# A change to a kernel

A Trainium2 kernel in Tile. Each change is traced through the code before it is run; then its result is given, and at the end why.

## The inputs

From the reference program:

~~~python
D_MODEL = 1024
BATCH = 1
SEQ = 256
DEPTH = 2
CHUNK = 64
EPS = 1e-6
GM_WIDTH = 1024
GM_GROUPS = 4
GM_BLOCK = 128
MLA_HEADS = 8
MLA_NOPE = 128
MLA_ROPE = 64
MLA_VDIM = 128
MLA_QK_DIM = MLA_NOPE + MLA_ROPE
MLA_Q_RANK = 384
MLA_KV_RANK = 256
MLA_WIDTH = MLA_HEADS * MLA_VDIM
ROPE_THETA = 10000.0
Q_BLOCK = 128
LRU_WIDTH = 1280
LRU_BLOCKS = 16
LRU_BW = LRU_WIDTH // LRU_BLOCKS
LRU_C = 8.0
CONV_W = 4
IN_SIZES = (GM_WIDTH, GM_WIDTH, GM_WIDTH, MLA_Q_RANK, MLA_KV_RANK, MLA_ROPE, MLA_WIDTH,
            LRU_WIDTH, LRU_WIDTH, D_MODEL, D_MODEL, D_MODEL)
N_IN = sum(IN_SIZES)
kernel_name = "hybrid_gmlp_mla_rglru_chunk_causal"
_drawn_inputs = setup_inputs
def setup_inputs(seed: int = 0) -> dict:
    key = jax.random.key(seed)
    ks = iter(jax.random.split(key, 32))
    L, D = DEPTH, D_MODEL
    def nrm(shape, scale):
        return jax.random.normal(next(ks), shape, jnp.float32) * scale
    def gain(shape):
        return 1.0 + nrm(shape, 0.02)
    a_init = jax.random.uniform(next(ks), (L, LRU_WIDTH), jnp.float32, 0.9, 0.999)
    s = a_init ** (1.0 / LRU_C)
    lam = jnp.log(s) - jnp.log1p(-s)
    return {
        "x": nrm((BATCH, SEQ, D), 1.0),
        "pre_norm_g": gain((L, D)),
        "w_in": nrm((L, D, N_IN), D ** -0.5),
        "gm_ln_g": gain((L, GM_WIDTH)),
        "gm_ln_b": nrm((L, GM_WIDTH), 0.02),
        "gm_ws": nrm((L, GM_GROUPS, GM_BLOCK, GM_BLOCK), GM_BLOCK ** -0.5),
        "gm_bs": 1.0 + nrm((L, GM_GROUPS, GM_BLOCK), 0.02),
        "mla_q_norm_g": gain((L, MLA_Q_RANK)),
        "mla_w_uq": nrm((L, MLA_Q_RANK, MLA_HEADS * MLA_QK_DIM), MLA_Q_RANK ** -0.5),
        "mla_kv_norm_g": gain((L, MLA_KV_RANK)),
        "mla_w_ukv": nrm((L, MLA_KV_RANK, MLA_HEADS * (MLA_NOPE + MLA_VDIM)), MLA_KV_RANK ** -0.5),
        "lru_conv_w": nrm((L, CONV_W, LRU_WIDTH), CONV_W ** -0.5),
        "lru_conv_b": nrm((L, LRU_WIDTH), 0.01),
        "lru_w_a": nrm((L, LRU_BLOCKS, LRU_BW, LRU_BW), LRU_BW ** -0.5),
        "lru_b_a": nrm((L, LRU_WIDTH), 0.01),
        "lru_w_x": nrm((L, LRU_BLOCKS, LRU_BW, LRU_BW), LRU_BW ** -0.5),
        "lru_b_x": nrm((L, LRU_WIDTH), 0.01),
        "lru_lambda": lam,
        "w_proj_a": nrm((L, GM_WIDTH, D), GM_WIDTH ** -0.5),
        "w_proj_b": nrm((L, MLA_WIDTH, D), MLA_WIDTH ** -0.5),
        "w_proj_c": nrm((L, LRU_WIDTH, D), LRU_WIDTH ** -0.5),
        "w_out": nrm((L, D, D), D ** -0.5),
        "post_norm_g": gain((L, D)),
    }
def setup_inputs(seed=0):
    import zlib
    import numpy as np
    out = dict(_drawn_inputs(seed))
    spreads = {}
    factors = {'gm_ln_g': 4.635,
     'gm_ln_b': 4.27,
     'gm_bs': 4.147,
     'mla_q_norm_g': 8.0,
     'mla_kv_norm_g': 8.0,
     'lru_b_a': 64.0,
     'lru_b_x': 64.0,
     'post_norm_g': 2.696,
     'lru_conv_b': 3.193}
    for name, (base, spread) in spreads.items():
        noise = np.random.default_rng([zlib.crc32(name.encode()), seed]).standard_normal(out[name].shape)
        drawn = base * np.exp(spread * noise) if base else spread * noise
        out[name] = __import__('jax').numpy.asarray(drawn.astype(out[name].dtype))
    for name, factor in factors.items():
        out[name] = (out[name] * factor).astype(out[name].dtype)
    return out
~~~

## The kernel

This version passes the check below. Parts that the changes do not touch are left out, as marked.

~~~python
from contextlib import ExitStack
import concourse.bass as bass
from concourse import mybir
from concourse._compat import with_exitstack
from concourse.masks import make_identity
F32 = mybir.dt.float32
F32R = mybir.dt.float32r
AF = mybir.ActivationFunctionType
ALU = mybir.AluOpType
AX = mybir.AxisListType
P = 128
L = 2
D = 1024
S = 256
NT = 2
EPS = 1e-6
KT = D // P
CW = 256
C_U, C_V, C_ZA, C_CQ, C_ZB, C_XC, C_ZC, C_GA, C_GB, C_GC = (
    0, 1024, 2048, 3072, 3776, 4800, 6080, 7360, 8384, 9408,
)
COLS = {"u": C_U, "v": C_V, "za": C_ZA, "zb": C_ZB, "xc": C_XC, "zc": C_ZC, "ga": C_GA, "gb": C_GB, "gc": C_GC}
QR, KVR = 384, 256
H, HN, HR, HV = 8, 128, 64, 128
W = 1280
NB, BW = 16, 80
GT = 5
CWID = 4
R_Q, R_KV, R_LG, R_LB, R_CW, R_CB, R_LAM, R_BA, R_BX, R_N = 0, 3, 5, 13, 21, 61, 71, 81, 97, 113
GB8, K1 = 8, 48
K2 = BW - K1
W2 = GB8 * BW
SLOT_W = 1296
ORDER = (
    ("wl", 0), ("xc", 0), ("turn", 0), ("xc", 1), ("conv", 0), ("uq", 0), ("conv", 1), ("xc", 2), ("ukv", 0),
    ("conv", 2), ("ukv", 1), ("decay", 0), ("ws", 0), ("xc", 3), ("uq", 1), ("attend", 0), ("shift", 0),
    ("uq", 2), ("v", 0),
    ("attend", 1), ("xc", 4), ("conv", 3), ("v", 1), ("conv", 4), ("uq", 3), ("attend", 2), ("split", 0),
    ("v", 2), ("v", 3), ("attend", 3), ("split", 1), ("norm", 0), ("u", 0), ("attend", 4),
    ("za", 0), ("u", 1), ("za", 1), ("attend", 5), ("u", 2), ("stack", 0), ("za", 2), ("u", 3), ("za", 3),
    ("la", 0), ("lx", 0), ("ga", 0), ("pa", 0), ("in", 0), ("stack", 1), ("ga", 1), ("r1", 0), ("pa", 1), ("la", 1), ("r2", 0),
    ("r3", 0), ("ga", 2), ("pa", 2), ("zb", 0), ("lx", 1), ("ga", 3), ("zb", 1), ("gb", 0), ("zb", 2), ("in", 1),
    ("zb", 3), ("r1", 1), ("pa", 3), ("pb", 0), ("r2", 1), ("gb", 1), ("pb", 1), ("r3", 1), ("zc", 0),
    ("gb", 2), ("pb", 2), ("zc", 1), ("zc", 2), ("zc", 3), ("zc", 4), ("gc", 0), ("pc", 0), ("gc", 1),
    ("gc", 2), ("pc", 1), ("gc", 3), ("pc", 2), ("rows", 0), ("pc", 3), ("gb", 3), ("pb", 3),
)
LATE = {"ga": 1, "gb": 1, "lx": 1, "pa": 1, "ukv": 1, "uq": 3, "v": 1, "xc": 1}
class Chunk:
    def __init__(self, kt, cols, src=None, lru=None, kind=None):
        self.kt, self.cols, self.src, self.lru, self.kind = kt, cols, src, lru, kind
    def part(self, which, k, c0, c1):
        if self.kind == "halves":
            return which[k // 4][:, k % 4, c0:c1]
        return which[:, k, c0:c1]
    def h(self, k, c0, c1):
        return self.part(self.hi, k, c0, c1)
    def l(self, k, c0, c1):
        return self.part(self.lo, k, c0, c1)
@with_exitstack
def tile_trunk(ctx: ExitStack, tc, I, out):
    nc = tc.nc
    const = ctx.enter_context(tc.tile_pool(name="const", bufs=1))
    wp = ctx.enter_context(tc.tile_pool(name="wp", bufs=1))
    sp = ctx.enter_context(tc.tile_pool(name="sp", bufs=16))
    tp = ctx.enter_context(tc.tile_pool(name="tp", bufs=1))
    sm = ctx.enter_context(tc.tile_pool(name="sm", bufs=2))
    dp = ctx.enter_context(tc.tile_pool(name="dp", bufs=1, space=bass.MemoryType.DRAM))
    psm = ctx.enter_context(tc.tile_pool(name="psm", bufs=1, space=bass.MemoryType.PSUM))
    n_ = [0]
    def nm(s):
        n_[0] += 1
        return f"{s}_{n_[0]}"
    def slot(s, shape, dt=F32):
        n = 1
        for v in shape:
            n *= v
        t = sp.tile([P, SLOT_W], dt, tag="slot", name=nm(s))
        v = t[:, :n]
        if len(shape) == 2:
            v = v.rearrange("p (a b) -> p a b", b=shape[1])
        return v
    def ring(pool, s, n, shape, dt=F32):
        bufs = [pool.tile(shape, dt, tag=f"{s}{i}", name=f"{s}{i}") for i in range(n)]
        turn = [0]
        def take(_=None):
            turn[0] += 1
            return bufs[(turn[0] - 1) % n]
        return take
    tmp = ring(tp, "t", 8, [P, 512])
    bank = ring(psm, "mm", 5, [P, 512])
    aux = ring(psm, "aux", 3, [P, 512])
    raw_ = ring(wp, "raw", 3, [P, 2048])
    pairs = [
        tuple(wp.tile([P, 2048], F32R, tag=f"{s}{i}", name=f"{s}{i}") for s in ("whi", "wlo")) for i in range(3)
    ]
    def small(s, n=1):
        return sm.tile([P, 16], F32, tag=s, name=nm(s))[:, :n]
    def f(x):
        return x.bitcast(F32)
    def v2(x, b):
        return x.rearrange("p (a b) -> p a b", b=b)
    mm = nc.tensor.matmul
    act = nc.scalar.activation
    V = nc.vector
    G = nc.gpsimd
    chunks = []
    def win(l, c0):
        return lambda: I["w_in"][l, :, c0 : c0 + CW].rearrange("(k p) c -> p k c", p=P)
    def proj(name, l, r0, nk, c0, n):
        return lambda: I[name][l, r0 : r0 + nk * P, c0 : c0 + n].rearrange("(k p) c -> p k c", p=P)
    ids = {}
    def add(key, c):
        ids[key] = len(chunks)
        chunks.append(c)
    for l in range(L):
        for j in range(4):
            c0, n = ((C_CQ, QR), (C_CQ + QR, KVR + HR))[j // 2]
            kind = "slot" if l and j == 3 else None
            add((l, "c", j), Chunk(4, n, proj("w_in", l, j % 2 * 4 * P, 4, c0, n), kind=kind))
        for key, j in ORDER:
            if key in COLS:
                c = Chunk(KT, CW, win(l, COLS[key] + j * CW))
            elif key == "uq":
                c = Chunk(3, 384, proj("mla_w_uq", l, 0, 3, j * 384, 384), kind="heads")
            elif key == "ukv":
                c = Chunk(2, 1024, proj("mla_w_ukv", l, 0, 2, j * 1024, 1024))
            elif key in ("la", "lx"):
                c = Chunk(GB8, 2 * BW, lru=("lru_w_" + key[1], l, j))
            elif key in ("pa", "pb", "pc"):
                c = Chunk(KT, CW, proj("w_proj_" + key[1], l, 0, KT, j * CW, CW))
            else:
                continue
            add((l, key, j), c)
            if key == "pc" and j % 2 == 0:
                add((l, "pd", j // 2), Chunk(2, 512, proj("w_proj_c", l, D, 2, j * CW, 512), kind="slot"))
        for j in (0, 2, 1, 3):
            add((l, "o", j), Chunk(KT, CW, proj("w_out", l, 0, KT, j * CW, CW), kind="halves" if j == 3 else None))
    state = {"dma": 0, "split": 0, "halves": False}
    def load(c, parts=1, mid=None):
        n = c.kt * c.cols
        c.raw = raw_()
        if c.lru is None:
            raw, src, m = v2(c.raw[:, :n], c.cols), c.src(), c.kt // parts
            for i in range(parts):
                nc.sync.dma_start(raw[:, i * m : (i + 1) * m], src[:, i * m : (i + 1) * m])
                if i == 0 and mid:
                    mid()
            return
        name, l, g = c.lru
        w = I[name][l, g * GB8 : (g + 1) * GB8].rearrange("b r c -> r b c")
        r1, r2 = (v2(c.raw[:, i * W2 : (i + 1) * W2], BW) for i in range(2))
        nc.sync.dma_start(r1[:BW], w)
        nc.sync.dma_start(r1[BW:], w[:K1])
        nc.sync.dma_start(r2[64 : BW + K2], w[64 - K2 :])
    def split(c, parts=1, mid=None):
        n = c.kt * c.cols
        if c.kind == "halves":
            c.hi, c.lo = [], []
            for i in range(2):
                src = v2(c.raw[:, i * 1024 : (i + 1) * 1024], CW)
                hi, lo = slot("whs", (4, CW), F32R), slot("wls", (4, CW), F32R)
                act(hi, src, AF.Copy)
                V.tensor_tensor(lo, src, f(hi), ALU.subtract)
                c.hi.append(hi)
                c.lo.append(lo)
            return
        if c.kind == "slot":
            hi, lo = slot("whs", (n,), F32R), slot("wls", (n,), F32R)
        else:
            c.pair = pairs.pop(0)
            hi, lo = c.pair
        c.hi, c.lo = v2(hi[:, :n], c.cols), v2(lo[:, :n], c.cols)
        if c.kind == "heads":
            raw = c.raw[:, :n].rearrange("p (k h r) -> p k h r", h=2, r=HN + HR)
            for a, b, o in ((0, HN, 0), (HN, HN + HR, 2 * HN)):
                w = b - a
                src = raw[:, :, :, a:b]
                h4, l4 = (v[:, :, o : o + 2 * w].rearrange("p k (h r) -> p k h r", r=w) for v in (c.hi, c.lo))
                act(h4, src, AF.Copy)
                V.tensor_tensor(l4, src, f(h4), ALU.subtract)
            return
        if c.lru:
            raw, r2 = c.raw[:, :W2], c.raw[64 : BW + K2, W2 : 2 * W2]
            act(hi[:, :W2], raw, AF.Copy)
            act(lo[64 : BW + K2, :W2], r2, AF.Copy)
            V.tensor_tensor(lo[:BW, :W2], raw[:BW], f(hi[:BW, :W2]), ALU.subtract)
            return
        for i in range(parts):
            w = slice(i * n // parts, (i + 1) * n // parts)
            act(hi[:, w], c.raw[:, w], AF.Copy)
            V.tensor_tensor(lo[:, w], c.raw[:, w], f(hi[:, w]), ALU.subtract)
            if i == 0 and mid:
                mid()
    def loads_to(i):
        while state["dma"] <= min(i, len(chunks) - 1):
            load(chunks[state["dma"]])
            state["dma"] += 1
    def pump(most=3, **how):
        while state["split"] < len(chunks) and most:
            c = chunks[state["split"]]
            if c.kind == "halves":
                if not state["halves"]:
                    return
            elif c.kind != "slot" and not pairs:
                return
            split(c, **how)
            how.pop("mid", None)
            state["split"] += 1
            most -= 1
            loads_to(state["split"] + 2)
    def get(*key):
        assert ids[key] < state["split"], key
        return chunks[ids[key]]
    def done(c, **how):
        pairs.append(c.pair)
        pump(**how)
    def fin(c, key, stage, **how):
        if LATE.get(key, 0) == stage:
            done(c, **how)
    def mm3(ps, lh, ll, rh, rl, start, stop):
        mm(ps, lh, rh, start=start, stop=False)
        mm(ps, lh, rl, start=False, stop=False)
        mm(ps, ll, rh, start=False, stop=stop)
    ident = const.tile([P, P], F32, name="ident")
    ones = const.tile([P, P], F32, name="ones")
    mhalf = const.tile([P, 2], F32, name="mhalf")
    cosT = const.tile([P, S], F32, name="cosT")
    sinT = const.tile([P, S], F32, name="sinT")
    cosK = const.tile([P, NT, 64], F32, name="cosK")
    sinK = const.tile([P, NT, 64], F32, name="sinK")
    krt = [const.tile([P, S], F32, name=f"krt{i}") for i in range(2)]
    hT = [const.tile([P, NT, KT, P], F32R, name=f"hT{i}") for i in range(2)]
    X = const.tile([P, NT, D], F32, name="X")
    def layer_consts(l, rows):
        G.memset(rows[64:R_N], 0.0)
        for name, r0, n in (
            ("mla_q_norm_g", R_Q, 3), ("mla_kv_norm_g", R_KV, 2), ("gm_ln_g", R_LG, 8), ("gm_ln_b", R_LB, 8),
            ("lru_conv_b", R_CB, 10), ("lru_lambda", R_LAM, 10),
        ):
            nc.sync.dma_start(rows[r0 : r0 + n], I[name][l].rearrange("(t p) -> t p", p=P))
        nc.sync.dma_start(rows[R_CW : R_CW + 40], I["lru_conv_w"][l].rearrange("w (t p) -> (w t) p", p=P))
        for name, r0 in (("lru_b_a", R_BA), ("lru_b_x", R_BX)):
            nc.sync.dma_start(rows[r0 : r0 + NB, :BW], I[name][l].rearrange("(b p) -> b p", p=BW))
        return {"rows": rows}
    def layer_gate_load(l, c):
        wsn = v2(tmp(), P)
        nc.sync.dma_start(wsn, I["gm_ws"][l].rearrange("g i j -> i g j"))
        bsb = const.tile([P, 512], F32, tag="bsb", name=nm("bsb"))
        nc.sync.dma_start(bsb, I["gm_bs"][l].rearrange("(o g) i -> o (g i)", o=1).to_broadcast([P, 512]))
        c["wsn"], c["bsb"] = wsn, bsb
    def layer_consts2(c):
        pt = const.tile([P, R_N], F32, tag="pt", name=nm("pt"))
        ps = aux("ptp")
        nc.tensor.transpose(ps[:, :R_N], c["rows"][:R_N], ident[:R_N, :R_N])
        V.tensor_copy(pt, ps[:, :R_N])
        c["pt"] = pt
    def layer_gate(c):
        ps = aux("wst")
        for g in range(4):
            nc.tensor.transpose(ps[:, g * P : (g + 1) * P], c["wsn"][:, g], ident)
        wst = const.tile([P, 512], F32, tag="wst", name=nm("wst"))
        act(wst, ps, AF.Copy)
        V.memset(v2(wst, P)[64:128, :, 0:64], 0.0)
        c["wst"] = wst
    def layer_decay(c):
        pt = c["pt"]
        lam = pt[:, R_LAM : R_LAM + 10]
        w = tmp("sp")
        neg, e, t, t2, p = (w[:, 16 * i : 16 * i + 10] for i in range(5))
# ... lines 270 to 282 left out
        sT = const.tile([P, 10], F32, tag="sT", name=nm("sT"))
        sA = const.tile([P, 10], F32, tag="sA", name=nm("sA"))
# ... lines 285 to 288 left out
    def row_bcast(name, l):
        t = slot(name, (D,))
        nc.sync.dma_start(t, I[name][l : l + 1].to_broadcast([P, D]))
        return t
    def sums(n):
        ss = small("ssq", n + 1)
        G.memset(ss[:, n : n + 1], EPS)
        return ss
    def rsqrt_sum(ss):
        r = small("rstd", 1)
        V.tensor_reduce(r, ss, axis=AX.X, op=ALU.add)
        G.tensor_tensor(r, r, mhalf[:, :1], ALU.pow)
        return r
    def mean_square(src, at):
        junk = tmp()
        act(junk[:, : src.shape[-1]], src, AF.Square, scale=D**-0.5, accum_out=at)
    def pre_norm(t, gains):
        ss = sums(2)
        for b in range(2):
            mean_square(X[:, t, b * 512 : (b + 1) * 512], ss[:, b : b + 1])
        r = rsqrt_sum(ss)
        h = slot("h", (D,))
        for b in range(2):
            cs = slice(b * 512, (b + 1) * 512)
            V.scalar_tensor_tensor(h[:, cs], X[:, t, cs], r, gains[b], ALU.mult, ALU.mult)
        return h
    def pre_transpose(t, h, take):
        for b in range(2):
            ps = take()
            for k in range(4):
                c0 = (b * 4 + k) * P
                nc.tensor.transpose(ps[:, k * P : (k + 1) * P], h[:, c0 : c0 + P], ident)
            hi = hT[0][:, t, b * 4 : b * 4 + 4]
            lo = hT[1][:, t, b * 4 : b * 4 + 4]
            act(hi, v2(ps, P), AF.Copy)
            V.tensor_tensor(lo, v2(ps, P), f(hi), ALU.subtract)
    def tok_mm(ps, c, t):
        for k in range(KT):
            lh, ll = hT[0][:, t, k], hT[1][:, t, k]
            rh, rl = c.h(k, 0, CW), c.l(k, 0, CW)
            mm(ps, lh, rh, start=k == 0, stop=False)
            mm(ps, lh, rl, start=False, stop=False)
            mm(ps, ll, rh, start=False, stop=k == KT - 1)
    def ch_mm(ps, c, seq=None):
        seq = seq or [(c, k, 0, hT[0][:, :, k], hT[1][:, :, k]) for k in range(KT)]
        for j in range(2):
            o = ps[:, j * S : (j + 1) * S]
            for i, (cc, k, c0, rh, rl) in enumerate(seq):
                a, b = c0 + j * P, c0 + (j + 1) * P
                oo = o if len(rh.shape) == 2 else v2(o, P)
                mm3(oo, cc.h(k, a, b), cc.l(k, a, b), rh, rl, i == 0, i == len(seq) - 1)
    def copy(e, o, i):
        if e == "A":
            act(o, i, AF.Copy)
        else:
            (V if e == "V" else G).tensor_copy(o, i)
    def split_act(hi, lo, src):
        act(hi, src, AF.Copy)
        V.tensor_tensor(lo, src, f(hi), ALU.subtract)
    with tc.manual_schedule():
# ... lines 349 to 365 left out
        def warm(n):
            for _ in range(n):
                mm(aux()[:, :P], ones, ones, start=True, stop=True)
        g0 = small("g0", KT)
        def first_norm(t):
            ss = sums(2)
            mean_square(X[:, t, :512], ss[:, 0:1])
            x = X[:, t, 512:]
            V.scalar_tensor_tensor(tmp(), x, 1.0 / D, x, ALU.mult, ALU.mult, accum_out=ss[:, 1:2])
            return rsqrt_sum(ss)
        def diagonal(r):
            d = tmp()[:, :P]
            V.tensor_scalar(d, ident, r, None, ALU.mult)
            return d
# ... lines 380 to 395 left out
        ps = aux()
# ... lines 397 to 399 left out
        def second_norm():
            r = first_norm(1)
            first_turn(0, d0, bank, lambda: ds.append(diagonal(r)))
            warm(1)
        split(chunks[0], parts=2, mid=second_norm)
        state["split"] = 1
        loads_to(3)
        def second_turn():
            first_turn(1, ds[0], aux, lambda: pump(1, parts=2))
            pump(parts=2)
        for l in range(L):
# ... lines 411 to 414 left out
            krr = [const.tile([P, 64], F32, tag=f"krr{t}", name=nm("krr")) for t in range(NT)]
# ... lines 416 to 433 left out
            def room():
                for c in free:
                    if c.kind != "slot":
                        done(c)
                free.clear()
# ... lines 439 to 516 left out
            def keys_values(j):
                c = get(l, "ukv", j)
                for i in range(2):
                    ps = bank()
                    for m in range(2):
                        a = (2 * i + m) * 256
                        for k in range(2):
                            mm3(ps[:, m * S : (m + 1) * S], c.h(k, a, a + P), c.l(k, a, a + P),
                                cT[0][:, 3 + k], cT[1][:, 3 + k], k == 0, k == 1)
                    act(kk[j][:, 2 * i : 2 * i + 2], v2(ps, S), AF.Copy)
                for t in range(NT):
                    ps = bank()
                    ts = slice(t * P, (t + 1) * P)
                    for k in range(2):
                        rh = c.hi[:, k].rearrange("p (h r) -> p h r", r=256)[:, :, P:]
                        rl = c.lo[:, k].rearrange("p (h r) -> p h r", r=256)[:, :, P:]
                        lh, ll = cT[0][:, 3 + k, ts], cT[1][:, 3 + k, ts]
                        mm(v2(ps, P), lh, rh, start=k == 0, stop=False)
                        mm(v2(ps, P), lh, rl, start=False, stop=False)
                        mm(v2(ps, P), ll, rh, start=False, stop=k == 1)
                    if t == 1:
                        fin(c, "ukv", 0)
                    act(vv[t][:, j * 512 : (j + 1) * 512], ps, AF.Copy)
                fin(c, "ukv", 1)
            def recur_in(j):
                c = get(l, "xc", j)
                ps = bank()
                ch_mm(ps, c)
                fin(c, "xc", 1)
                for i in range(2):
                    m = 2 * j + i
                    act(xp[m // GT][:, m % GT, 3:], ps[:, i * S : (i + 1) * S], AF.Copy)
                    act(xc[m // GT][:, m % GT], ps[:, i * S : (i + 1) * S], AF.Identity,
                        scale=pt[:, R_CW + 30 + m : R_CW + 31 + m], bias=pt[:, R_CB + m : R_CB + m + 1])
                fin(c, "xc", 0)
            def conv(j):
                for w in range(3):
                    for m in (2 * j, 2 * j + 1):
                        g, i = divmod(m, GT)
                        V.scalar_tensor_tensor(
                            xc[g][:, i], xp[g][:, i, w : w + S],
                            pt[:, R_CW + w * 10 + m : R_CW + w * 10 + m + 1], xc[g][:, i], ALU.mult, ALU.add,
                        )
            def conv_split(g):
                cv[g] = [xc[g]]
                for w in ("xh", "xl"):
                    x = slot(w, (GT, S), F32R)
                    if w == "xh":
                        act(x, xc[g], AF.Copy)
                    else:
                        V.tensor_tensor(x, xc[g], f(cv[g][1]), ALU.subtract)
                    d = dp.tile([GT * P, S], F32, tag=f"{w}{g}", name=nm(w))
                    nc.sync.dma_start(d.rearrange("(k p) s -> p k s", p=P), f(x))
                    cv[g] += [x, d]
            def conv_stack(g):
                _, _, dh, _, dl = cv[g]
                xs = [[slot("xs", (GB8 // 2, S), F32R) for _ in range(2)] for _ in range(2)]
                for i in range(2):
                    rows = slice(i * W2 // 2, (i + 1) * W2 // 2)
                    bh, bl = (d[rows].rearrange("(b r) s -> r b s", r=BW) for d in (dh, dl))
                    nc.sync.dma_start(f(xs[0][i][:BW]), bh)
                    nc.sync.dma_start(f(xs[0][i][BW:]), bl[:K1])
                    nc.sync.dma_start(f(xs[1][i][:BW]), bh)
                    nc.sync.dma_start(f(xs[1][i][BW : BW + K2]), bl[K1:])
                cv[g].append(xs)
            cv = {}
            oT = [slot("oT", (4, S)) for _ in range(2)]
            scale = 1.0 / float(HN + HR) ** 0.5
            hd = {}
            def scores(i):
                scs = [bank(), bank()]
                for a, sc in enumerate(scs):
                    h = 2 * i + a
                    qn, kn, kr = q[h // 4][:, h % 4], kk[h // 4][:, h % 4], krt[a]
                    qp = qr[:, i]
                    mm(sc[:, 0:P], qn[:, 0:P], kn[:, 0:P], start=True, stop=False)
                    mm(sc[:, 0:P], qp[:, 0:P], kr[:, 0:P], start=False, stop=True)
                    mm(sc[:, P : 3 * P], qn[:, P:], kn, start=True, stop=False)
                    mm(sc[:, P : 3 * P], qp[:, P:], kr, start=False, stop=True)
                return scs
            def softmax(scs):
                m = small("max", 6)
                for a, sc in enumerate(scs):
                    V.memset(v2(sc, P)[0:64, 0:3:2, 64:128], -1e30)
                    V.tensor_reduce(m[:, 3 * a : 3 * a + 3], v2(sc[:, : 3 * P], P), axis=AX.X, op=ALU.max)
                V.tensor_scalar(m, m, -scale, None, ALU.mult)
                m2 = v2(m, 3)
                V.tensor_tensor(m2[:, :, 1:2], m2[:, :, 1:2], m2[:, :, 2:3], ALU.min)
                p = [tmp()[:, : 3 * P], tmp()[:, : 3 * P]]
                s = small("sum", 4)
                for a, sc in enumerate(scs):
                    act(p[a][:, :P], sc[:, :P], AF.Exp, bias=m[:, 3 * a : 3 * a + 1], scale=scale,
                        accum_out=s[:, 2 * a : 2 * a + 1])
                    act(p[a][:, P:], sc[:, P : 3 * P], AF.Exp, bias=m[:, 3 * a + 1 : 3 * a + 2], scale=scale,
                        accum_out=s[:, 2 * a + 1 : 2 * a + 2])
                V.reciprocal(s, s)
# ... lines 613 to 616 left out
            def flip(p):
                ps = [aux(), aux()]
                for a in range(2):
                    for i in range(3):
                        nc.tensor.transpose(ps[a][:, i * P : (i + 1) * P], p[a][:, i * P : (i + 1) * P], ident)
                pT = [tmp()[:, : 3 * P], tmp()[:, : 3 * P]]
                for a in range(2):
                    act(pT[a], ps[a][:, : 3 * P], AF.Copy)
                return pT
            def values(i, pT):
                ps = aux()
                for a in range(2):
                    o = ps[:, a * S : (a + 1) * S]
                    hc = slice((2 * i + a) * P, (2 * i + a + 1) * P)
                    mm(o, vv[0][:, hc], pT[a][:, : 2 * P], start=True, stop=False)
                    mm(o[:, P:], vv[1][:, hc], pT[a][:, 2 * P :], start=False, stop=True)
                act(oT[i // 2][:, i % 2 * 2 : i % 2 * 2 + 2], v2(ps, S), AF.Copy)
            def attend(i):
                if i < 4:
                    scs = scores(i)
                if 0 <= i - 1 < 4:
                    hd["T", i - 1] = flip(hd[i - 1])
                if 0 <= i - 2 < 4:
                    values(i - 2, hd["T", i - 2])
                if i < 4:
                    hd[i] = softmax(scs)
            vn, bst = [], []
            st = [small(f"st{t}", 12) for t in range(NT)]
            def gate_values(j):
                c = get(l, "v", j)
                if not vn:
                    vn.extend(slot("vn", (D,)) for _ in range(NT))
                    bst.extend(sm.tile([P, 4, 6], F32, tag=f"bst{t}", name=nm("bst")) for t in range(NT))
# ... lines 650 to 659 left out
            def gate_norm(_):
                for t in range(NT):
                    V.bn_aggr(st[t][:, 0:2], bst[t])
                for t in range(NT):
                    G.tensor_scalar(st[t][:, 2:3], st[t][:, 1:2], 1.0, EPS, ALU.mult, ALU.add)
                    G.tensor_tensor(st[t][:, 3:4], st[t][:, 2:3], mhalf[:, :1], ALU.pow)
                    V.tensor_scalar(vn[t], vn[t], st[t][:, 0:1], st[t][:, 3:4], ALU.subtract, ALU.mult)
# ... lines 667 to 669 left out
            def gate_shift(_):
                ps = aux()
                mm(ps, ones, lc["wst"], start=True, stop=True)
                rb = tmp()
                act(rb, ps, AF.Copy)
                for k in range(KT):
                    gs = slice(k // 2 * P, (k // 2 + 1) * P)
                    G.tensor_scalar(shift[:, k], rb[:, gs], pt[:, R_LB + k : R_LB + k + 1], None, ALU.mult)
                    G.tensor_tensor(shift[:, k], shift[:, k], lc["bsb"][:, gs], ALU.add)
            def gate_u(j):
                c = get(l, "u", j)
                held["u"] = bank()
                ch_mm(held["u"], c)
                done(c)
            def gate_a(j):
# ... lines 685 to 699 left out
                for i in range(2):
                    ct = 2 * j + i
                    V.scalar_tensor_tensor(
                        v2(y[:, i * S : (i + 1) * S], P), v2(pm[:, i * S : (i + 1) * S], P),
                        pt[:, R_LG + ct : R_LG + ct + 1], shift[:, ct : ct + 1].to_broadcast([P, 2, P]),
                        ALU.mult, ALU.add,
                    )
                V.tensor_tensor(y, y, sg, ALU.mult)
                fin(c, "za", 0)
                g, i0 = j // 2, (j % 2) * 2
                split_act(ya[0][g][:, i0 : i0 + 2], ya[1][g][:, i0 : i0 + 2], v2(y, S))
                fin(c, "za", 2)
            acc = [slot("acc", (4, S)) for _ in range(2)]
            mg = [[slot("mg", (4, S), F32R) for _ in range(2)] for _ in range(2)]
            summed = [0] * 4
            def gate(key):
                def step(j):
                    c = get(l, key, j)
                    pg = bank()
                    ch_mm(pg, c)
                    fin(c, key, 1)
                    held[key, j] = tmp()
                    act(held[key, j], pg, AF.Sigmoid)
                    fin(c, key, 0)
                return step
            def gated(key, src, n):
                def step(j):
                    c = get(l, key, j)
                    pp, sg = bank(), held["g" + key[1], j]
                    seq = [(c, k, 0, *(src[w][k // n][:, k % n] for w in range(2))) for k in range(KT)]
                    if key == "pc":
                        d = get(l, "pd", j // 2)
                        for k in range(KT, 2 * n):
                            seq.append((d, k - KT, (j % 2) * CW, *(src[w][k // n][:, k % n] for w in range(2))))
                    ch_mm(pp, c, seq)
                    fin(c, key, 1)
                    g, i0 = j // 2, (j % 2) * 2
                    a = acc[g][:, i0 : i0 + 2]
                    if summed[j]:
                        V.tensor_tensor(sg, pp, sg, ALU.mult)
                        V.tensor_tensor(a, a, v2(sg, S), ALU.add)
                    else:
                        V.tensor_tensor(a, v2(sg, S), v2(pp, S), ALU.mult)
                    summed[j] += 1
                    if summed[j] == 3:
                        split_act(mg[0][g][:, i0 : i0 + 2], mg[1][g][:, i0 : i0 + 2], a)
                    fin(c, key, 0, parts=1 + (sum(summed) == 12))
                return step
            hs, gates = {}, {}
            def lru_gate(key, row):
                def step(g):
                    xs = cv[g][-1]
                    c = get(l, key, g)
                    wh, wl = (t.rearrange("p a b -> p (a b)") for t in (c.hi, c.lo))
                    d = dp.tile([GT * P, S], F32, tag=f"{key}{g}", name=nm(key))
                    rows = d.rearrange("(b r) s -> r b s", r=BW)
                    for b0 in range(0, GB8, 2):
                        ps, o = bank(), tmp()
                        for i in range(2):
                            b = b0 + i
                            ws = slice(b * BW, (b + 1) * BW)
                            x1, x2 = (x[b // 4][:, b % 4] for x in xs)
                            pb = ps[:BW, i * S : (i + 1) * S]
                            mm(pb, wh[:, ws], x1, start=True, stop=False)
                            mm(pb, wl[: BW + K2, ws], x2[: BW + K2], start=False, stop=True)
                        if b0 == GB8 - 2:
                            fin(c, key, 0)
                        for i in range(2):
                            r = row + g * GB8 + b0 + i
                            act(o[:BW, i * S : (i + 1) * S], ps[:BW, i * S : (i + 1) * S], AF.Sigmoid,
                                bias=pt[:BW, r : r + 1])
                        nc.sync.dma_start(rows[:, b0 : b0 + 2], v2(o[:BW], S))
                    fin(c, key, 1)
                    gates[key, g] = d
                return step
            def gate_in(g):
                for key in ("la", "lx"):
                    o = slot(key, (GT, S))
                    nc.sync.dma_start(o, gates[key, g].rearrange("(k p) s -> p k s", p=P))
                    gates[key, g] = o
            def recur1(g):
                r, ig = gates["la", g], gates["lx", g]
                a, u = slot("a", (GT, S)), slot("u", (GT, S))
                V.tensor_tensor(ig, ig, cv[g][0], ALU.mult)
                for m in range(GT):
                    act(a[:, m], r[:, m], AF.Exp, scale=lc["sA"][:, g * GT + m : g * GT + m + 1])
                for m in range(GT):
                    act(r[:, m], r[:, m], AF.Tanh, scale=lc["sT"][:, g * GT + m : g * GT + m + 1])
                V.tensor_tensor(u, a, a, ALU.mult)
                hs[g] = r, ig, a, u
            def recur2(g):
                r, ig, a, u = hs[g]
                V.scalar_tensor_tensor(u, u, 1.0, r, ALU.add, ALU.mult)
                V.tensor_scalar(u, u, 0.0, None, ALU.max)
                act(u, u, AF.Sqrt)
            def recur3(g):
                r, ig, a, u = hs[g]
                V.tensor_tensor(ig, ig, u, ALU.mult)
                for m in range(GT):
                    V.tensor_tensor_scan(r[:, m], a[:, m], ig[:, m], 0.0, ALU.mult, ALU.add)
                hs[g] = r
            yb = [[slot("yb", (4, S), F32R) for _ in range(2)] for _ in range(2)]
            yc = [[slot("yc", (GT, S), F32R) for _ in range(2)] for _ in range(2)]
            def gate_out(key, src, dst, n):
                def step(j):
                    c = get(l, key, j)
                    ps = bank()
                    ch_mm(ps, c)
                    fin(c, key, 1)
                    sg, y = tmp(), tmp()
                    act(sg, ps, AF.Sigmoid)
                    V.tensor_tensor(sg, ps, sg, ALU.mult)
                    runs = []
                    for m, k in [(2 * j, 2)] if 2 * j % n < n - 1 else [(2 * j, 1), (2 * j + 1, 1)]:
                        o = (m - 2 * j) * S
                        g, i0 = m // n, m % n
                        yy = v2(y[:, o : o + k * S], S)
                        V.tensor_tensor(yy, v2(sg[:, o : o + k * S], S), src[g][:, i0 : i0 + k], ALU.mult)
                        runs.append((dst[0][g][:, i0 : i0 + k], dst[1][g][:, i0 : i0 + k], yy))
                    fin(c, key, 0)
                    for r in runs:
                        split_act(*r)
                    fin(c, key, 2)
                return step
            gains = {}
            def rows(_):
                gains["post"] = row_bcast("post_norm_g", l)
                if l + 1 < L:
                    gains["pre"] = row_bcast("pre_norm_g", l + 1)
            steps = {
                "xc": recur_in, "turn": turn_ranks, "conv": conv, "uq": queries, "ukv": keys_values,
                "attend": attend, "v": gate_values, "norm": gate_norm, "split": conv_split, "stack": conv_stack,
                "shift": gate_shift, "u": gate_u, "za": gate_a,
                "in": gate_in, "la": lru_gate("la", R_BA), "lx": lru_gate("lx", R_BX), "r1": recur1, "r2": recur2, "r3": recur3,
                "ga": gate("ga"), "gb": gate("gb"), "gc": gate("gc"),
                "pa": gated("pa", ya, 4), "pb": gated("pb", yb, 4), "pc": gated("pc", yc, GT),
                "zb": gate_out("zb", oT, yb, 4), "zc": gate_out("zc", hs, yc, GT), "rows": rows,
                "decay": lambda _: layer_decay(lc), "ws": lambda _: layer_gate(lc), "wl": lambda _: layer_gate_load(l, lc),
            }
            for key, j in ORDER:
                steps[key](j)
            state["halves"] = True
            pump()
            state["halves"] = False
            def omm(po, t, j, ks):
                c = get(l, "o", j)
                ts = slice(t * P, (t + 1) * P)
                for k in ks:
                    mh, ml = mg[0][k // 4][:, k % 4, ts], mg[1][k // 4][:, k % 4, ts]
                    rh, rl = c.h(k, 0, CW), c.l(k, 0, CW)
                    mm(po[j], mh, rh, start=k == 0, stop=False)
                    mm(po[j], mh, rl, start=False, stop=False)
                    mm(po[j], ml, rh, start=False, stop=k == KT - 1)
            def outs():
                b = {0: bank(), 2: bank(), 1: aux(), 3: aux()}
                return {j: b[j][:, :CW] for j in b}
            def post_part(po, j, ss, y):
                mean_square(po[j], ss[:, j : j + 1])
                post_gain(po, j, y)
            def post_gain(po, j, y):
                cs = slice(j * CW, (j + 1) * CW)
                V.tensor_tensor(y[:, cs], po[j], gains["post"][:, cs], ALU.mult)
            def post_norm(t, r, y):
                for c0, c1 in ((0, 512), (512, 1024)) if l + 1 < L else ((0, 512), (512, 768), (768, 1024)):
                    V.scalar_tensor_tensor(X[:, t, c0:c1], y[:, c0:c1], r, X[:, t, c0:c1], ALU.mult, ALU.add)
                    if l == L - 1:
                        nc.sync.dma_start(out[0, t * P : (t + 1) * P, c0:c1], X[:, t, c0:c1])
            po, ss, y = outs(), sums(4), slot("y", (D,))
            for j, ks in ((0, range(6)), (2, range(6)), (0, range(6, 8)), (2, range(6, 8)), (1, range(8)), (3, range(8))):
# ... lines 869 to 872 left out
            po, ss, y = outs(), sums(4), slot("y", (D,))
            for i, j in enumerate((0, 2, 1, 3)):
                omm(po, 1, j, range(KT))
                if i == 0 and l + 1 < L:
# ... lines 877 to 891 left out
_INS = [
# ... lines 893 to 896 left out
def _rope_tables():
    import numpy as np
    pos = np.arange(S, dtype=np.float32)
    inv = np.float32(10000.0) ** (-np.arange(0, HR, 2, dtype=np.float32) / np.float32(HR))
    ang = pos[:, None] * inv[None, :].astype(np.float32)
    c, s = np.cos(ang).astype(np.float32), np.sin(ang).astype(np.float32)
    cos_k = np.concatenate([c, c], axis=1)
    sin_k = np.concatenate([-s, s], axis=1)
    cos_t = np.concatenate([cos_k.T, cos_k.T], axis=0)
    sin_t = np.concatenate([sin_k.T, sin_k.T], axis=0)
    return {k: np.ascontiguousarray(v) for k, v in
            (("cosT", cos_t), ("sinT", sin_t), ("cosK", cos_k), ("sinK", sin_k))}
def kernel(**inputs):
# ... lines 910 to 918 left out
    for name, value in given.items():
        a = _np.ascontiguousarray(value)
        arrays[f"in_{name}_dram"] = a
        args[name] = nc.dram_tensor(
            f"in_{name}_dram", a.shape, _mybir.dt.from_np(a.dtype), kind="ExternalInput"
        ).ap()
    out = nc.dram_tensor("out_0_dram", (1, S, D), F32, kind="ExternalOutput").ap()
# ... lines 926 to 930 left out
~~~

## The check

Each version is built for the chip and then run in the instruction-level simulator with its race detector on. The run must end, and the outputs must be finite and agree with the reference within bounds. A version can fail by a data race, a semaphore race, a deadlock, NaN or inf, wrong values, a read of memory that it has not written, or a refusal by the build. The simulator fills memory that was never written with NaN and refuses most reads of bytes that still belong to an earlier tile. Tile gives a tile its slot at its first write; tiles of one tag take their slots in the order in which the code first writes them, while other ready work may be reordered; a deadlock over slots is found when the kernel is built.

## Change 1, to the kernel above

~~~diff
--- before.py
+++ after.py
@@ -26,25 +26,28 @@
 NB, BW = 16, 80
 GT = 5
 CWID = 4
-R_Q, R_KV, R_LG, R_LB, R_CW, R_CB, R_LAM, R_BA, R_BX, R_N = 0, 3, 5, 13, 21, 61, 71, 81, 97, 113
-GB8, K1 = 8, 48
+R_Q, R_KV, R_LG, R_LB, R_CW, R_CB, R_LAM, R_N = 0, 3, 5, 13, 21, 61, 71, 81
+NH, K1 = 4, 47
 K2 = BW - K1
-W2 = GB8 * BW
+WH = NH * BW
+W2 = 2 * WH
+B1 = BW + 1
 SLOT_W = 1296
 ORDER = (
     ("wl", 0), ("xc", 0), ("turn", 0), ("xc", 1), ("conv", 0), ("uq", 0), ("conv", 1), ("xc", 2), ("ukv", 0),
     ("conv", 2), ("ukv", 1), ("decay", 0), ("ws", 0), ("xc", 3), ("uq", 1), ("attend", 0), ("shift", 0),
     ("uq", 2), ("v", 0),
-    ("attend", 1), ("xc", 4), ("conv", 3), ("v", 1), ("conv", 4), ("uq", 3), ("attend", 2), ("split", 0),
-    ("v", 2), ("v", 3), ("attend", 3), ("split", 1), ("norm", 0), ("u", 0), ("attend", 4),
-    ("za", 0), ("u", 1), ("za", 1), ("attend", 5), ("u", 2), ("stack", 0), ("za", 2), ("u", 3), ("za", 3),
-    ("la", 0), ("lx", 0), ("ga", 0), ("pa", 0), ("in", 0), ("stack", 1), ("ga", 1), ("r1", 0), ("pa", 1), ("la", 1), ("r2", 0),
-    ("r3", 0), ("ga", 2), ("pa", 2), ("zb", 0), ("lx", 1), ("ga", 3), ("zb", 1), ("gb", 0), ("zb", 2), ("in", 1),
-    ("zb", 3), ("r1", 1), ("pa", 3), ("pb", 0), ("r2", 1), ("gb", 1), ("pb", 1), ("r3", 1), ("zc", 0),
-    ("gb", 2), ("pb", 2), ("zc", 1), ("zc", 2), ("zc", 3), ("zc", 4), ("gc", 0), ("pc", 0), ("gc", 1),
+    ("attend", 1), ("xc", 4), ("v", 1), ("uq", 3), ("attend", 2),
+    ("v", 2), ("v", 3), ("attend", 3), ("norm", 0), ("u", 0), ("attend", 4),
+    ("za", 0), ("split", 0), ("u", 1), ("za", 1), ("conv", 3), ("attend", 5), ("u", 2), ("za", 2), ("conv", 4),
+    ("stack", 0), ("u", 3), ("stack", 1), ("za", 3), ("split", 1), ("lg", 0), ("ga", 0), ("pa", 0), ("lg", 1),
+    ("ga", 1), ("pa", 1), ("in", 0), ("stack", 2), ("ga", 2), ("pa", 2), ("r1", 0), ("zb", 0), ("r2", 0),
+    ("lg", 2), ("ga", 3), ("pa", 3), ("r3", 0), ("stack", 3), ("zb", 1), ("zb", 2), ("lg", 3), ("zb", 3),
+    ("gb", 0), ("pb", 0), ("in", 1), ("gb", 1), ("r1", 1), ("pb", 1), ("r2", 1), ("gb", 2), ("r3", 1), ("pb", 2),
+    ("zc", 0), ("zc", 1), ("zc", 2), ("zc", 3), ("zc", 4), ("gc", 0), ("pc", 0), ("gc", 1),
     ("gc", 2), ("pc", 1), ("gc", 3), ("pc", 2), ("rows", 0), ("pc", 3), ("gb", 3), ("pb", 3),
 )
-LATE = {"ga": 1, "gb": 1, "lx": 1, "pa": 1, "ukv": 1, "uq": 3, "v": 1, "xc": 1}
+LATE = {"ga": 1, "gb": 1, "lg": 1, "pa": 1, "ukv": 1, "uq": 3, "v": 1, "xc": 1}
 class Chunk:
     def __init__(self, kt, cols, src=None, lru=None, kind=None):
         self.kt, self.cols, self.src, self.lru, self.kind = kt, cols, src, lru, kind
@@ -124,8 +127,8 @@
                 c = Chunk(3, 384, proj("mla_w_uq", l, 0, 3, j * 384, 384), kind="heads")
             elif key == "ukv":
                 c = Chunk(2, 1024, proj("mla_w_ukv", l, 0, 2, j * 1024, 1024))
-            elif key in ("la", "lx"):
-                c = Chunk(GB8, 2 * BW, lru=("lru_w_" + key[1], l, j))
+            elif key == "lg":
+                c = Chunk(2 * NH, 2 * BW, lru=(l, j))
             elif key in ("pa", "pb", "pc"):
                 c = Chunk(KT, CW, proj("w_proj_" + key[1], l, 0, KT, j * CW, CW))
             else:
@@ -146,12 +149,15 @@
                 if i == 0 and mid:
                     mid()
             return
-        name, l, g = c.lru
-        w = I[name][l, g * GB8 : (g + 1) * GB8].rearrange("b r c -> r b c")
-        r1, r2 = (v2(c.raw[:, i * W2 : (i + 1) * W2], BW) for i in range(2))
-        nc.sync.dma_start(r1[:BW], w)
-        nc.sync.dma_start(r1[BW:], w[:K1])
-        nc.sync.dma_start(r2[64 : BW + K2], w[64 - K2 :])
+        l, g = c.lru
+        for i, x in enumerate("ax"):
+            at = slice(i * WH, (i + 1) * WH)
+            w = I["lru_w_" + x][l, g * NH : (g + 1) * NH].rearrange("b r c -> r b c")
+            r1, r2 = v2(c.raw[:, at], BW), v2(c.raw[:, W2 + i * WH : W2 + (i + 1) * WH], BW)
+            nc.sync.dma_start(r1[:BW], w)
+            nc.sync.dma_start(r1[B1:], w[:K1])
+            nc.sync.dma_start(c.raw[BW:B1, at], I["lru_b_" + x][l : l + 1, g * WH : (g + 1) * WH])
+            nc.sync.dma_start(r2[64 : B1 + K2], w[K1 - (B1 - 64) :])
     def split(c, parts=1, mid=None):
         n = c.kt * c.cols
         if c.kind == "halves":
@@ -180,10 +186,10 @@
                 V.tensor_tensor(l4, src, f(h4), ALU.subtract)
             return
         if c.lru:
-            raw, r2 = c.raw[:, :W2], c.raw[64 : BW + K2, W2 : 2 * W2]
+            raw, r2 = c.raw[:, :W2], c.raw[64 : B1 + K2, W2 : 2 * W2]
             act(hi[:, :W2], raw, AF.Copy)
-            act(lo[64 : BW + K2, :W2], r2, AF.Copy)
-            V.tensor_tensor(lo[:BW, :W2], raw[:BW], f(hi[:BW, :W2]), ALU.subtract)
+            act(lo[64 : B1 + K2, :W2], r2, AF.Copy)
+            V.tensor_tensor(lo[:B1, :W2], raw[:B1], f(hi[:B1, :W2]), ALU.subtract)
             return
         for i in range(parts):
             w = slice(i * n // parts, (i + 1) * n // parts)
@@ -232,15 +238,12 @@
     hT = [const.tile([P, NT, KT, P], F32R, name=f"hT{i}") for i in range(2)]
     X = const.tile([P, NT, D], F32, name="X")
     def layer_consts(l, rows):
-        G.memset(rows[64:R_N], 0.0)
         for name, r0, n in (
             ("mla_q_norm_g", R_Q, 3), ("mla_kv_norm_g", R_KV, 2), ("gm_ln_g", R_LG, 8), ("gm_ln_b", R_LB, 8),
             ("lru_conv_b", R_CB, 10), ("lru_lambda", R_LAM, 10),
         ):
             nc.sync.dma_start(rows[r0 : r0 + n], I[name][l].rearrange("(t p) -> t p", p=P))
         nc.sync.dma_start(rows[R_CW : R_CW + 40], I["lru_conv_w"][l].rearrange("w (t p) -> (w t) p", p=P))
-        for name, r0 in (("lru_b_a", R_BA), ("lru_b_x", R_BX)):
-            nc.sync.dma_start(rows[r0 : r0 + NB, :BW], I[name][l].rearrange("(b p) -> b p", p=BW))
         return {"rows": rows}
     def layer_gate_load(l, c):
         wsn = v2(tmp(), P)
@@ -568,18 +571,16 @@
                     d = dp.tile([GT * P, S], F32, tag=f"{w}{g}", name=nm(w))
                     nc.sync.dma_start(d.rearrange("(k p) s -> p k s", p=P), f(x))
                     cv[g] += [x, d]
-            def conv_stack(g):
-                _, _, dh, _, dl = cv[g]
-                xs = [[slot("xs", (GB8 // 2, S), F32R) for _ in range(2)] for _ in range(2)]
-                for i in range(2):
-                    rows = slice(i * W2 // 2, (i + 1) * W2 // 2)
-                    bh, bl = (d[rows].rearrange("(b r) s -> r b s", r=BW) for d in (dh, dl))
-                    nc.sync.dma_start(f(xs[0][i][:BW]), bh)
-                    nc.sync.dma_start(f(xs[0][i][BW:]), bl[:K1])
-                    nc.sync.dma_start(f(xs[1][i][:BW]), bh)
-                    nc.sync.dma_start(f(xs[1][i][BW : BW + K2]), bl[K1:])
-                cv[g].append(xs)
-            cv = {}
+            def conv_stack(h):
+                _, _, dh, _, dl = cv[h // 2]
+                rows = slice(h % 2 * WH, (h % 2 + 1) * WH)
+                bh, bl = (d[rows].rearrange("(b r) s -> r b s", r=BW) for d in (dh, dl))
+                st2[h] = [slot("xs", (NH, S), F32R) for _ in range(2)]
+                for x, b in zip(st2[h], (bl[:K1], bl[K1:])):
+                    G.memset(f(x[64:96]), 1.0)
+                    nc.sync.dma_start(f(x[:BW]), bh)
+                    nc.sync.dma_start(f(x[B1 : B1 + b.shape[0]]), b)
+            cv, st2 = {}, {}
             oT = [slot("oT", (4, S)) for _ in range(2)]
             scale = 1.0 / float(HN + HR) ** 0.5
             hd = {}
@@ -746,32 +747,24 @@
                     fin(c, key, 0, parts=1 + (sum(summed) == 12))
                 return step
             hs, gates = {}, {}
-            def lru_gate(key, row):
-                def step(g):
-                    xs = cv[g][-1]
-                    c = get(l, key, g)
-                    wh, wl = (t.rearrange("p a b -> p (a b)") for t in (c.hi, c.lo))
-                    d = dp.tile([GT * P, S], F32, tag=f"{key}{g}", name=nm(key))
-                    rows = d.rearrange("(b r) s -> r b s", r=BW)
-                    for b0 in range(0, GB8, 2):
+            def lru_gates(h):
+                x1, x2 = st2[h]
+                c = get(l, "lg", h)
+                wh, wl = (t.rearrange("p a b -> p (a b)") for t in (c.hi, c.lo))
+                for i, key in enumerate(("la", "lx")):
+                    if h % 2 == 0:
+                        gates[key, h // 2] = dp.tile([GT * P, S], F32, tag=f"{key}{h // 2}", name=nm(key))
+                    rows = gates[key, h // 2][h % 2 * WH : (h % 2 + 1) * WH].rearrange("(b r) s -> r b s", r=BW)
+                    for b0 in range(0, NH, 2):
                         ps, o = bank(), tmp()
-                        for i in range(2):
-                            b = b0 + i
-                            ws = slice(b * BW, (b + 1) * BW)
-                            x1, x2 = (x[b // 4][:, b % 4] for x in xs)
-                            pb = ps[:BW, i * S : (i + 1) * S]
-                            mm(pb, wh[:, ws], x1, start=True, stop=False)
-                            mm(pb, wl[: BW + K2, ws], x2[: BW + K2], start=False, stop=True)
-                        if b0 == GB8 - 2:
-                            fin(c, key, 0)
-                        for i in range(2):
-                            r = row + g * GB8 + b0 + i
-                            act(o[:BW, i * S : (i + 1) * S], ps[:BW, i * S : (i + 1) * S], AF.Sigmoid,
-                                bias=pt[:BW, r : r + 1])
+                        for b in (b0, b0 + 1):
+                            ws = slice(i * WH + b * BW, i * WH + (b + 1) * BW)
+                            pb = ps[:BW, (b - b0) * S : (b - b0 + 1) * S]
+                            mm(pb, wh[:, ws], x1[:, b], start=True, stop=False)
+                            mm(pb, wl[: B1 + K2, ws], x2[: B1 + K2, b], start=False, stop=True)
+                        act(o[:BW], ps[:BW], AF.Sigmoid)
                         nc.sync.dma_start(rows[:, b0 : b0 + 2], v2(o[:BW], S))
-                    fin(c, key, 1)
-                    gates[key, g] = d
-                return step
+                fin(c, "lg", 1)
             def gate_in(g):
                 for key in ("la", "lx"):
                     o = slot(key, (GT, S))
@@ -830,7 +823,7 @@
                 "xc": recur_in, "turn": turn_ranks, "conv": conv, "uq": queries, "ukv": keys_values,
                 "attend": attend, "v": gate_values, "norm": gate_norm, "split": conv_split, "stack": conv_stack,
                 "shift": gate_shift, "u": gate_u, "za": gate_a,
-                "in": gate_in, "la": lru_gate("la", R_BA), "lx": lru_gate("lx", R_BX), "r1": recur1, "r2": recur2, "r3": recur3,
+                "in": gate_in, "lg": lru_gates, "r1": recur1, "r2": recur2, "r3": recur3,
                 "ga": gate("ga"), "gb": gate("gb"), "gc": gate("gc"),
                 "pa": gated("pa", ya, 4), "pb": gated("pb", yb, 4), "pc": gated("pc", yc, GT),
                 "zb": gate_out("zb", oT, yb, 4), "zc": gate_out("zc", hs, yc, GT), "rows": rows,
~~~

### Trace

1. Hunks, in the diff's order.
 - Constants: `R_BA`/`R_BX` go, `R_N` 113 to 81; `NH, K1 = 4, 47`, so `K2`=33, `WH`=320, `W2`=640, `B1`=81. `ORDER` is rewritten: "la"/"lx" become "lg" 0..3, "stack" runs 0..3, and conv 3, conv 4 and both splits move later.
 - Chunk list and `load`: an "lg" chunk holds both gates of four blocks, with a bias row at partition 80.
 - `split`: partition bounds 81 and 114 replace 80 and 112.
 - `layer_consts`: the memset and two bias loads go.
 - `conv_stack`: two "xs" slots per half group, a Pool memset, three kinds of DMA; result in `st2`.
 - `lru_gates`: banks, `tmp`, DRAM tags `la0`..`lx1`; Sigmoid without bias.
 - `steps`: the names.

2. Constant rows. Does the transpose of `c["rows"][:R_N]` read unwritten bytes without the memset? The ranges are 0-2, 3-4, 5-12, 13-20, 21-60, 61-70, 71-80. Each row takes 128 values, so all of [81,128] is loaded. The old memset served the 80-wide bias rows, now gone. Remaining printed readers of `pt` stop at `R_LAM`+10=81. Closed.

3. Weight bytes. For i=0, raw columns 0:320: `r1[:BW]` fills partitions 0-79, `c.raw[BW:B1, at]` fills 80 from a [1,320] source, `r1[B1:]` fills 81-127 with w rows 0-46 (47 rows). i=1 does columns 320:640. `r2[64 : B1 + K2]` is partitions 64-113, 50 rows, and its source `w[K1 - (B1 - 64) :]` is w[30:80], also 50. Partition 81 gets w[47]. The r2 columns are 640:1280, inside raw's 2048.

4. `split`. `act(hi[:, :W2], raw, AF.Copy)` reads 128 written partitions. `act(lo[64 : B1 + K2, :W2], r2, ...)` writes lo 64-113, then the VectorE subtract overwrites 0-80. Left: lo weights 0-79, lo bias 80, rounded w[47:80] at 81-113. Operands start at 0 or 64. The overlap on 64-80 is same-tile write after write, which Tile orders. Closed.

5. Stack operand. h=3: `rows` is 320:640 of cv[1]'s 640 rows; `bh` and `bl` are [80,4,256]. `G.memset(f(x[64:96]), 1.0)` comes first, then DMAs overwrite 0-79 and 81-127 (x1) or 81-113 (x2). Partition 80 keeps 1.0. The memset is on SBUF, which Pool may write. Matmuls read x1 on 128 partitions and x2 on `[: B1 + K2]`=114: all written. `cv[g]` keeps five entries, since the result no longer goes into it, so both halves unpack.

6. Arithmetic. wh·x1 = Whi·xh + bhi + Whi[0:47]·xl[0:47]. wl·x2 = Wlo·xh + blo + Whi[47:80]·xl[47:80]. Together this is the three-term product plus the whole bias. For gate i, `ws` begins at i·320+b·80; last trip i=1, b=3 gives 560:640. Each matmul pair ends before the next `start` in its bank. The Trainium skill's PSUM page says `first_mm` clears bits, not data, and the first half is not accumulated into again. Each ps has 512 columns and one Sigmoid reads it all.

7. DRAM gates. `gates[key, 0]` is made at h=0, rows 0:320; h=1 writes 320:640; "in" 0 comes after lg 1, "in" 1 after lg 3. r1, r2, r3 and zc follow. Every row is written before `gate_in` reads it.

8. Producer order. conv 0-2 precede split 0; conv 3, conv 4 precede split 1; xc 4 precedes conv 3; stack 0, 1 follow split 0; stack 2, 3 follow split 1; each lg follows its stack. zb follows attend 5, pb follows zb 3, pa 0 follows za 3. Chunks are added in the same `ORDER`, so `get` meets pairs in sequence; "lg" releases by `fin(c, "lg", 1)`.

9. Ring overwrites. `tmp` is eight fixed tiles, so could a held one be overwritten? ga/pa pairs are adjacent. gb 1 to pb 1 and gb 2 to pb 2 have only r1 or r3 between, which take none. The steps dropped or added between attends (conv, split) also take none, so the p and pT distances stay. `held["u"]`: between u and za come only attend 4 or stack 1, and neither calls `bank()`. Closed.

10. Slots: does the new order need more than 16? Before uq 3: q 2, kk 2, vv 2, qr 1, cT 2, vn 2, xc 2, xp 1, shift 1 = 15, if every hidden allocation is a slot. At stack 1: xc 2, vn 2, shift 1, oT 2, ya 4, xs 4 = 15. At zb 0: xc[1] 1, oT 2, ya 4 (pa 3 is pending), acc 2, r/ig/a/u 4, xs of half 2 2 = 15; yb hi is the 16th and yb lo the 17th.

11. Is that seventeenth a deadlock? The first write of lo is the VectorE subtract in `split_act`. lg 2's xs pair is freed by PE matmuls alone. Their weights were split when ga 2 gave back its pair, before zb 0; their xs DMAs were issued at stack 2. Their four banks are those of ga 1, pa 1, ga 2 and pa 2, whose readers all precede this subtract. PE therefore runs lg 2, two slots return, and VectorE continues even if it holds its own order. The earlier version has the same shape at "rows" in layer 0: yb 4, yc 4, acc 1, mg 4, pd 2, post, pre = 17, with pc 3 releasing. After lg 2: 15; pa 3 leaves 11, r3 leaves 8. No cycle shows.

12. Weighing. Space: no pool grows. ya, shift, q and cT allocations are left out, so step 10 is an upper bound in part. Riskiest new access: x[80] of "xs" and raw[80]; `G.memset(f(x[64:96]), 1.0)` and the bias DMA close them. What remains is the slot wait at zb 0, which PE's lg 2 resolves unless the builder allocates in one total order. Forecast: the version should pass.

Verdict before the run: it passes the check (chance of passing: 80 in 100).

### Result

The version passed the check.

## Why change 1 passed

A near version deadlocked:

~~~text
DeadlockException: Deadlock detected!
Tile u_89_2319 (needed by I-2331, InstTensorTensor from kernel.py::785) is waiting for a slot of tag 'slot' of pool 'sp' (bufs=16); all of that tag's slots are held by a_88_2318, acc_38_404, acc_39_405, la_82_2190, lx_83_2192, oT_29_395, oT_30_396, xc_28_392, xs_84_2194, xs_85_2195, xs_86_2196, xs_87_2197, ya_33_399, ya_34_400, ya_35_401, ya_36_402.
If the tiles on a line above must be live at the same time, raise bufs= for their tag or give some of them another tag.
  line 923, in kernel: with _tile.TileContext(nc) as tc:
~~~

From that version to this one (the hunks that bear on the fault; 3 others are left out):

~~~diff
--- before.py
+++ after.py
@@ -38,14 +39,14 @@
     ("uq", 2), ("v", 0),
     ("attend", 1), ("xc", 4), ("v", 1), ("uq", 3), ("attend", 2),
-    ("v", 2), ("v", 3), ("attend", 3), ("norm", 0), ("u", 0), ("attend", 4), ("split", 0),
-    ("za", 0), ("u", 1), ("za", 1), ("conv", 3), ("attend", 5), ("stack", 0), ("u", 2), ("za", 2), ("conv", 4),
-    ("u", 3), ("split", 1), ("za", 3), ("la", 0), ("ga", 0), ("pa", 0), ("lx", 0), ("ga", 1), ("pa", 1),
-    ("in", 0), ("stack", 1), ("ga", 2), ("pa", 2), ("r1", 0), ("zb", 0), ("la", 1), ("r2", 0), ("ga", 3), ("pa", 3),
-    ("r3", 0), ("lx", 1), ("zb", 1), ("zb", 2), ("in", 1), ("zb", 3), ("gb", 0), ("r1", 1), ("pb", 0), ("gb", 1),
-    ("r2", 1), ("pb", 1), ("r3", 1), ("zc", 0),
-    ("gb", 2), ("pb", 2), ("zc", 1), ("zc", 2), ("zc", 3), ("zc", 4), ("gc", 0), ("pc", 0), ("gc", 1),
+    ("v", 2), ("v", 3), ("attend", 3), ("norm", 0), ("u", 0), ("attend", 4),
+    ("za", 0), ("split", 0), ("u", 1), ("za", 1), ("conv", 3), ("attend", 5), ("u", 2), ("za", 2), ("conv", 4),
+    ("stack", 0), ("u", 3), ("stack", 1), ("za", 3), ("split", 1), ("lg", 0), ("ga", 0), ("pa", 0), ("lg", 1),
+    ("ga", 1), ("pa", 1), ("in", 0), ("stack", 2), ("ga", 2), ("pa", 2), ("r1", 0), ("zb", 0), ("r2", 0),
+    ("lg", 2), ("ga", 3), ("pa", 3), ("r3", 0), ("stack", 3), ("zb", 1), ("zb", 2), ("lg", 3), ("zb", 3),
+    ("gb", 0), ("pb", 0), ("in", 1), ("gb", 1), ("r1", 1), ("pb", 1), ("r2", 1), ("gb", 2), ("r3", 1), ("pb", 2),
+    ("zc", 0), ("zc", 1), ("zc", 2), ("zc", 3), ("zc", 4), ("gc", 0), ("pc", 0), ("gc", 1),
     ("gc", 2), ("pc", 1), ("gc", 3), ("pc", 2), ("rows", 0), ("pc", 3), ("gb", 3), ("pb", 3),
 )
-LATE = {"ga": 1, "gb": 1, "la": 1, "lx": 1, "pa": 1, "ukv": 1, "uq": 3, "v": 1, "xc": 1}
+LATE = {"ga": 1, "gb": 1, "lg": 1, "pa": 1, "ukv": 1, "uq": 3, "v": 1, "xc": 1}
 class Chunk:
     def __init__(self, kt, cols, src=None, lru=None, kind=None):
@@ -127,6 +128,6 @@
             elif key == "ukv":
                 c = Chunk(2, 1024, proj("mla_w_ukv", l, 0, 2, j * 1024, 1024))
-            elif key in ("la", "lx"):
-                c = Chunk(GB8, 2 * BW, lru=("lru_w_" + key[1], l, j))
+            elif key == "lg":
+                c = Chunk(2 * NH, 2 * BW, lru=(l, j))
             elif key in ("pa", "pb", "pc"):
                 c = Chunk(KT, CW, proj("w_proj_" + key[1], l, 0, KT, j * CW, CW))
@@ -569,16 +572,14 @@
                     nc.sync.dma_start(d.rearrange("(k p) s -> p k s", p=P), f(x))
                     cv[g] += [x, d]
-            def conv_stack(g):
-                _, _, dh, _, dl = cv[g]
-                xs = [[slot("xs", (GB8 // 2, S), F32R) for _ in range(2)] for _ in range(2)]
-                for i in range(2):
-                    rows = slice(i * W2 // 2, (i + 1) * W2 // 2)
-                    bh, bl = (d[rows].rearrange("(b r) s -> r b s", r=BW) for d in (dh, dl))
-                    for x, b in ((xs[0][i], bl[:K1]), (xs[1][i], bl[K1:])):
-                        G.memset(f(x[64:96]), 1.0)
-                        nc.sync.dma_start(f(x[:BW]), bh)
-                        nc.sync.dma_start(f(x[B1 : B1 + b.shape[0]]), b)
-                cv[g].append(xs)
-            cv = {}
+            def conv_stack(h):
+                _, _, dh, _, dl = cv[h // 2]
+                rows = slice(h % 2 * WH, (h % 2 + 1) * WH)
+                bh, bl = (d[rows].rearrange("(b r) s -> r b s", r=BW) for d in (dh, dl))
+                st2[h] = [slot("xs", (NH, S), F32R) for _ in range(2)]
+                for x, b in zip(st2[h], (bl[:K1], bl[K1:])):
+                    G.memset(f(x[64:96]), 1.0)
+                    nc.sync.dma_start(f(x[:BW]), bh)
+                    nc.sync.dma_start(f(x[B1 : B1 + b.shape[0]]), b)
+            cv, st2 = {}, {}
             oT = [slot("oT", (4, S)) for _ in range(2)]
             scale = 1.0 / float(HN + HR) ** 0.5
@@ -747,27 +748,22 @@
                 return step
             hs, gates = {}, {}
-            def lru_gate(key):
-                def step(g):
-                    xs = cv[g][-1]
-                    c = get(l, key, g)
-                    wh, wl = (t.rearrange("p a b -> p (a b)") for t in (c.hi, c.lo))
-                    d = dp.tile([GT * P, S], F32, tag=f"{key}{g}", name=nm(key))
-                    rows = d.rearrange("(b r) s -> r b s", r=BW)
-                    for b0 in range(0, GB8, 2):
+            def lru_gates(h):
+                x1, x2 = st2[h]
+                c = get(l, "lg", h)
+                wh, wl = (t.rearrange("p a b -> p (a b)") for t in (c.hi, c.lo))
+                for i, key in enumerate(("la", "lx")):
+                    if h % 2 == 0:
+                        gates[key, h // 2] = dp.tile([GT * P, S], F32, tag=f"{key}{h // 2}", name=nm(key))
+                    rows = gates[key, h // 2][h % 2 * WH : (h % 2 + 1) * WH].rearrange("(b r) s -> r b s", r=BW)
+                    for b0 in range(0, NH, 2):
                         ps, o = bank(), tmp()
-                        for i in range(2):
-                            b = b0 + i
-                            ws = slice(b * BW, (b + 1) * BW)
-                            x1, x2 = (x[b // 4][:, b % 4] for x in xs)
-                            pb = ps[:BW, i * S : (i + 1) * S]
-                            mm(pb, wh[:, ws], x1, start=True, stop=False)
-                            mm(pb, wl[: B1 + K2, ws], x2[: B1 + K2], start=False, stop=True)
-                        if b0 == GB8 - 2:
-                            fin(c, key, 0)
+                        for b in (b0, b0 + 1):
+                            ws = slice(i * WH + b * BW, i * WH + (b + 1) * BW)
+                            pb = ps[:BW, (b - b0) * S : (b - b0 + 1) * S]
+                            mm(pb, wh[:, ws], x1[:, b], start=True, stop=False)
+                            mm(pb, wl[: B1 + K2, ws], x2[: B1 + K2, b], start=False, stop=True)
                         act(o[:BW], ps[:BW], AF.Sigmoid)
                         nc.sync.dma_start(rows[:, b0 : b0 + 2], v2(o[:BW], S))
-                    fin(c, key, 1)
-                    gates[key, g] = d
-                return step
+                fin(c, "lg", 1)
             def gate_in(g):
                 for key in ("la", "lx"):
~~~

The places that decide are `("r1", 0)` and `("zb", 0)`, counted against the 16 slots.

In the near version `conv_stack(1)` took four "xs" slots before `("r1", 0)`. The message lists them with a, la, lx, one xc, two oT, two acc and four ya: 16. `V.tensor_tensor(u, a, a, ALU.mult)` needs a seventeenth.

The lists imply a cycle. Both gates read all four xs, so only `("lx", 1)` frees them. Its weights wait for the pair that `("la", 1)` gives back, and their `lo` subtract on VectorE is traced after `u`. The ya slots need `("pa", 3)`, whose weights wait for the pair of `("zb", 0)`, also later.

Now `st2[h] = [slot("xs", (NH, S), F32R) for _ in range(2)]` takes two slots per half, and one "lg" chunk serves both gates. Fourteen slots are held at `u`, which is the fifteenth. At `("zb", 0)` the yb lo tile is still a seventeenth, but lg 2 frees two: its weights took the pair of `("ga", 2)` and were split before that write.

The deciding rule, from the check's statement and the message: a first write waits for a slot, so what releases one must not queue behind it.

On a chip. No chip run of this version is shown, and a pass in the simulator leaves that open.

The trace in hindsight. The forecast was right. Steps 10 and 11 decided it: the count of 17 at `("zb", 0)` recounts as 1+2+4+2+4+2=15 plus two yb tiles, and lg 2's weights and four banks are indeed free of the waiting subtract. 

The result settles the doubt left in step 12, whether the builder would refuse the wait at zb 0. Step 10 rests partly on left-out allocations of ya, shift, q and cT, which step 12 said. Its list of peaks skips `("split", 1)`; that comes after za 3 and stays below 16.

To carry over. When steps over a shared slot tag are reordered, count the slots at each first write, and where the count passes `bufs`, check that the releasing step's weights were already split on the engine that waits.
